# A change to a kernel

A Trainium2 kernel in raw Bass for eight cores. Each change is traced through the code before it is run; then its result is given, and at the end why.

## The inputs

From the reference program:

~~~python
D_MODEL = 1024
BATCH = 1
SEQ = 1024
DEPTH = 1
ATT_HEAD_DIM = 64
ATT_HEADS_PER_GROUP = 8
ATT_GROUPS = ((128, 1), (512, 4), (2048, 16))
ATT_N_HEADS = ATT_HEADS_PER_GROUP * len(ATT_GROUPS)
ATT_WIDTH = ATT_N_HEADS * ATT_HEAD_DIM
ATT_OUT_WIDTH = ATT_HEADS_PER_GROUP * ATT_HEAD_DIM
ATT_BLOCK = 128
ROPE_THETA = 500000.0
ROPE_DIM = ATT_HEAD_DIM // 4
HGRN_EXPAND = 128
HGRN_HEADS = D_MODEL // HGRN_EXPAND
HGRN_KEY_DIM = HGRN_EXPAND
HGRN_VAL_DIM = D_MODEL // HGRN_HEADS
HGRN_WIDTH = HGRN_HEADS * HGRN_KEY_DIM
HGRN_V_WIDTH = HGRN_HEADS * HGRN_VAL_DIM
HGRN_CHUNK = 64
N_BRANCH = 2
MIX_IN_WIDTH = 3 * ATT_WIDTH + 2 * HGRN_WIDTH + 2 * HGRN_V_WIDTH + N_BRANCH * D_MODEL
D_FF = 2816
PLE_DIM = 256
ALPHA = (2 * DEPTH) ** 0.25
BETA = (8 * DEPTH) ** -0.25
LN_EPS = 1e-5
RMS_EPS = 1e-6
kernel_name = "hybrid_dilated_attn_hgrn2_macaron_deepnorm"
_drawn_inputs = setup_inputs
def setup_inputs(seed: int = 0) -> dict:
    key = jax.random.key(seed)
    ks = jax.random.split(key, 24)
    f32 = jnp.float32
    def nrm(k, shape, scale):
        return jax.random.normal(k, shape, f32) * scale
    def gain(k, shape):
        return 1.0 + 0.05 * jax.random.normal(k, shape, f32)
    def bias(k, shape):
        return 0.02 * jax.random.normal(k, shape, f32)
    x = jax.random.normal(ks[0], (BATCH, SEQ, D_MODEL), f32)
    p = jax.random.normal(ks[1], (DEPTH, BATCH, SEQ, PLE_DIM), f32)
    start = jax.random.randint(ks[2], (BATCH, 1), 0, 4096, dtype=jnp.int32)
    positions = start + jnp.arange(SEQ, dtype=jnp.int32)[None, :]
    return {
        "x": x,
        "p": p,
        "positions": positions,
        "ffn1_w_in": nrm(ks[3], (DEPTH, D_MODEL, 2 * D_FF), D_MODEL ** -0.5),
        "ffn1_w_out": nrm(ks[4], (DEPTH, D_FF, D_MODEL), BETA * D_FF ** -0.5),
        "ln1_g": gain(ks[5], (DEPTH, D_MODEL)),
        "ln1_b": bias(ks[6], (DEPTH, D_MODEL)),
        "w_mix_in": nrm(ks[7], (DEPTH, D_MODEL, MIX_IN_WIDTH), D_MODEL ** -0.5),
        "hgrn_lb_logits": nrm(ks[8], (DEPTH + 1, HGRN_WIDTH), 0.5),
        "hgrn_norm_g": gain(ks[9], (DEPTH, HGRN_V_WIDTH)),
        "w_proj_attn": nrm(ks[10], (DEPTH, ATT_OUT_WIDTH, D_MODEL), ATT_OUT_WIDTH ** -0.5),
        "w_proj_hgrn": nrm(ks[11], (DEPTH, HGRN_V_WIDTH, D_MODEL), HGRN_V_WIDTH ** -0.5),
        "w_mix_out": nrm(ks[12], (DEPTH, D_MODEL, D_MODEL), BETA * D_MODEL ** -0.5),
        "ln2_g": gain(ks[13], (DEPTH, D_MODEL)),
        "ln2_b": bias(ks[14], (DEPTH, D_MODEL)),
        "ffn2_w_in": nrm(ks[15], (DEPTH, D_MODEL, 2 * D_FF), D_MODEL ** -0.5),
        "ffn2_w_out": nrm(ks[16], (DEPTH, D_FF, D_MODEL), BETA * D_FF ** -0.5),
        "ln3_g": gain(ks[17], (DEPTH, D_MODEL)),
        "ln3_b": bias(ks[18], (DEPTH, D_MODEL)),
        "ple_w_proj": nrm(ks[19], (DEPTH, PLE_DIM, D_MODEL), BETA * PLE_DIM ** -0.5),
        "ple_w_gate": nrm(ks[20], (DEPTH, D_MODEL, D_MODEL), D_MODEL ** -0.5),
    }
def setup_inputs(seed=0):
    import zlib
    import numpy as np
    out = dict(_drawn_inputs(seed))
    spreads = {}
    factors = {'hgrn_lb_logits': 6.108, 'hgrn_norm_g': 7.347, 'ln2_b': 2.962, 'ln3_b': 3.028}
    for name, (base, spread) in spreads.items():
        noise = np.random.default_rng([zlib.crc32(name.encode()), seed]).standard_normal(out[name].shape)
        drawn = base * np.exp(spread * noise) if base else spread * noise
        out[name] = __import__('jax').numpy.asarray(drawn.astype(out[name].dtype))
    for name, factor in factors.items():
        out[name] = (out[name] * factor).astype(out[name].dtype)
    return out
~~~

## The kernel

This version passes the check below. Parts that the changes do not touch are left out, as marked.

~~~python
import math
import numpy as np
import concourse.bass as bass
from concourse import mybir
from contextlib import ExitStack
F32 = mybir.dt.float32
F32R = mybir.dt.float32r
I32 = mybir.dt.int32
ACT = mybir.ActivationFunctionType
ALU = mybir.AluOpType
CORES = 8
P = 128
# ... lines 13 to 15 left out
DM = 1024
HALF = 512
KT = DM // P
TT = SEQ // P
D_FF = 2816
FT = D_FF // P
FFN_STEPS = FT // 2
# ... lines 23 to 27 left out
DH = 64
# ... lines 29 to 32 left out
ROPE_THETA = 500000.0
ATT_SCALE = DH ** -0.5
HEADS = 8
LEVELS = [1, 2, 4, 8, 16, 32, 64]
PLE_DIM = 256
ROPE_COLS = SEQ + ROPE_HALF
F32_BYTES = 4
# ... lines 40 to 46 stand in the diff
FIRST_UNIT = FILL_BASE - OUT_UNITS
RAW_BEFORE = 2 * FT // RAW_SLOTS
MORE_OUT = 6
RAW_RING = RAW_SLOTS + MORE_OUT
class Step:
    def __init__(self, sem):
        self.sem, self.count = sem, 0
    def after(self, eng, instruction):
        self.count += 1
        instruction.then_inc(self.sem, 1)
        eng.wait_ge(self.sem, self.count)
class Weights:
# ... lines 59 to 69 left out
        self.used = ctx.enter_context(nc.semaphore("w_used"))
    def raw_place(self, u):
        at = u - FIRST_UNIT
# ... lines 73 to 106 left out
    def done(self, eng, base, j):
        eng.wait_ge(self.used, base + j - FIRST_UNIT + 1 + SLOTS)
    def wait(self, pe, base, j):
        pe.wait_ge(self.ready, base + j - FIRST_UNIT + 1 + RAW_SLOTS)
class Core:
    pass
def product(pe, out, pairs, start=True, stop=True, onto=False):
    n = len(pairs)
    for x, (s_hi, s_lo, m_hi, m_lo) in enumerate(pairs):
        pe.matmul(out, s_hi, m_hi, start=start and x == 0, stop=False, skip_group_check=onto)
        pe.matmul(out, s_hi, m_lo, start=False, stop=False, skip_group_check=onto)
# ... lines 118 to 124 stand in the diff
            return ctx.enter_context(nc.sbuf_tensor(f"{name}_{n}", shape, dt))
        def sem(n):
            return ctx.enter_context(nc.semaphore(f"{name}_ln_{n}"))
        self.K, self.index = K, index
        self.stats = sb("stats", [P, TT, 2, 6])
        self.mean_var = sb("mean_var", [P, TT, 2])
        self.std, self.rstd, self.shift = sb("std", [P, TT]), sb("rstd", [P, TT]), sb("shift", [P, TT])
        self.eps = sb("eps", [P, 1])
        self.y = y
        self.cols = sb("cols", [P, 2, KT])
# ... lines 135 to 137 left out
        self.turned, self.y_ready, self.high_ready = (sem(n) for n in ("turned", "y_ready", "high_ready"))
        self.low_ready = sem("low_even"), sem("low_odd")
    def loads(self, sp):
        sp.dma_start(self.cols[:, :, :], self.K.ln_cols_dram[self.index, :, :, :]).then_inc(self.loaded, 16)
    def statistics(self, dve, t):
        if t == 0:
            dve.memset(self.eps[:, :], LN_EPS)
        for c in range(2):
            ins = dve.bn_stats(self.stats[:, t, c, :], self.K.acc[:, t, c * HALF:(c + 1) * HALF])
        self.step.count += 1
        ins.then_inc(self.step.sem, 1)
    def moments(self, dve, group):
        dve.wait_ge(self.step.sem, self.step.count)
        for t in range(*LN_TILES[group]):
            ins = dve.bn_aggr(self.mean_var[:, t, :], self.stats[:, t, :, :].rearrange("p a b -> p (a b)"))
        ins.then_inc(self.var_ready, 1)
    def deviations(self, act, group):
        tiles = slice(*LN_TILES[group])
        act.wait_ge(self.var_ready, group + 1)
        act.activation(self.std[:, tiles], self.mean_var[:, tiles, 1], ACT.Sqrt, bias=self.eps[:, :]).then_inc(self.std_ready, 1)
    def scales(self, dve, group):
        tiles = slice(*LN_TILES[group])
# ... lines 160 to 163 left out
    def group(self, t):
        return [t < last for _, last in LN_TILES].index(True)
    def row_scalar(self, act, t):
        acc = self.K.acc
        act.wait_ge(self.scale_ready, self.group(t) + 1)
        act.activation(acc[:, t, :], acc[:, t, :], ACT.Identity, bias=self.shift[:, t:t + 1],
                       scale=self.rstd[:, t:t + 1]).then_inc(self.xn_ready, 1)
    def row_gpsimd(self, pool, t):
        acc = self.K.acc
        pool.wait_ge(self.scale_ready, self.group(t) + 1)
        pool.tensor_scalar(acc[:, t, :], acc[:, t, :], self.rstd[:, t:t + 1], self.shift[:, t:t + 1],
                           ALU.mult, ALU.add).then_inc(self.xn_ready, 1)
    def turn(self, pe, n):
# ... lines 177 to 187 stand in the diff
        return (slice(None), n % KT, slice(first * P, last * P))
# ... lines 189 to 203 stand in the diff
        act.activation(y, turned, ACT.Identity, bias=bias, scale=gain).then_inc(self.y_ready, 1)
    def high(self, act, n):
        act.wait_ge(self.y_ready, n + 1)
        act.activation(self.K.hT_hi[self.part(n)], self.y[:, n % 4, self.width(n)], ACT.Copy).then_inc(self.high_ready, 1)
    def low(self, eng, n):
        eng.wait_ge(self.high_ready, n + 1)
        if n < KT:
            eng.tensor_copy(self.K.own_h[:, n * OWN:(n + 1) * OWN], self.y[:, n % 4, 0:OWN])
        eng.tensor_tensor(self.K.hT_lo[self.part(n)], self.y[:, n % 4, self.width(n)], self.K.hT_hi[self.part(n)].bitcast(F32),
                          ALU.subtract).then_inc(self.low_ready[n % 2], 1)
    def gpsimd(self, pool):
        for n in range(0, KT, 2):
            self.low(pool, n)
        self.row_gpsimd(pool, TT - 1)
HG_BLOCKS = 2
# ... lines 219 to 225 stand in the diff
STEPS += [("out", n) for n in range(MIXED_FROM + MIXED, OUT_UNITS)] + [("fill", n) for n in range(MIXED, FILL_UNITS)]
# ... lines 227 to 241 stand in the diff
FORM_BANK = (0, 1, 2, 0, 3, 2, 3)
OPENS = (P1, P6, P5, P7)
SUM_OF = {P5: 1, P6: 2, P7: 3, P3: 4}
LAST_PAIR = FT - 1
EARLY_PAIRS = 2
EARLY_FORM = {(0, 0): P6, (0, 1): P2, (1, 0): P5, (1, 1): P4}
X12_FORM = FORMS
# ... lines 249 to 251 left out
LATER = [(p, j) for p in range(EARLY_PAIRS, FT) for j in range(FORMS)]
# ... lines 253 to 267 left out
def out_unit(n):
    f = n % FT
    return 6 * (f // 2) + 4 + f % 2
def ffn_block(nc, K, name):
    W, ps, hT_hi, hT_lo, ident = K.W, K.ps, K.hT_hi, K.hT_lo, K.ident
    with ExitStack() as ctx:
        def sb(n, shape, dt=F32):
            return ctx.enter_context(nc.sbuf_tensor(f"{name}_{n}", shape, dt))
        def at(n, shape, place, dt=F32):
# ... lines 277 to 279 left out
        acc = K.acc
# ... lines 281 to 297 left out
        top, bottom, left, right = slice(0, KT // 2), slice(KT // 2, KT), slice(0, HALF), slice(HALF, SEQ)
        def quarter(rows, cols):
            return hT_hi[:, rows, cols], hT_lo[:, rows, cols]
# ... lines 301 to 311 left out
        def x_pieces(j, h):
# ... lines 313 to 316 left out
            return [(odd_hi[:, P1:P1 + 1, :], odd_lo[:, P1:P1 + 1, :], slice(2, 3)),
                    (x12_rest[:, 0:1, :], x12_rest[:, 1:2, :], slice(3, 4))]
# ... lines 319 to 343 left out
        tok_high, tok_ready, x_sum, x_diff = sem("tok_high"), sem("tok_ready"), sem("x_sum"), sem("x_diff")
        x_in = [sem(f"x_in{n}") for n in range(4)]
        sum_made, w_high, w_ready, product_done = sem("sum_made"), sem("w_high"), sem("w_ready"), sem("product_done")
        first_kept, p5_kept, p7_kept, left_silu, right_silu = (sem(n) for n in ("first_kept", "p5_kept", "p7_kept", "left_silu", "right_silu"))
        combined = sem("combined")
        right_step, g_left_made = sem("right_step"), sem("g_left_made")
        right_stored, left_stored = sem("right_stored"), sem("left_stored")
# ... lines 351 to 357 stand in the diff
            return p + 1 if p < EARLY_PAIRS else 3 * p - 1
        def c12_made(p):
            return p + 3 if p < EARLY_PAIRS else 3 * p
        def c21_made(p):
            return p + 3 if p < EARLY_PAIRS else 3 * p + 1
        def sums_made(p):
            return 4 * (p - EARLY_PAIRS)
# ... lines 365 to 372 left out
        def x_part(h):
            return slice(2 * h, 2 * h + 2)
        def made(eng, p, j):
            if (p, j) in PRODUCT_AT:
                eng.wait_ge(product_done, PRODUCT_AT[p, j])
        def g_cols(n):
            tiles = PASSES[n // FT]
            return slice(tiles[0] * P, (tiles[-1] + 1) * P)
        def g_place(n):
            width = g_cols(n).stop - g_cols(n).start
            first = HALF - width if n // FT == 2 else 0
            return (slice(None), n % G_SLOTS, slice(first, first + width))
# ... lines 385 to 388 left out
        def out_tiles(q, f):
            return (2, 3, 0, 1) if q == 0 and f == FT - 1 else PASSES[q]
        @block.sync
        def _(sp):
# ... lines 393 to 413 left out
            def load_g(n):
# ... lines 415 to 418 left out
                if n < FT:
                    sp.wait_ge(left_stored, 16 * (n + 1))
                elif n == FT:
                    sp.wait_ge(right_stored, 16 * FT)
                sp.dma_start(g_raw[g_place(n)], K.g_rows[n % FT, :, g_cols(n)]).then_inc(g_in[n % G_SLOTS], 16)
            def load_step(at):
                what, n = STEPS[at]
# ... lines 426 to 437 left out
            sp.dma_start(ident[:, :], K.ident_dram).then_inc(K.const_ready, 16)
            L.loads(sp)
# ... lines 440 to 446 left out
            for p in range(2 * EARLY_PAIRS, FT):
# ... lines 448 to 456 left out
            for n in range(2, 4):
                for j in (P1, P2, P4):
                    sp.wait_ge(w_ready, FORM_AT[LAST_PAIR, j])
                sp.wait_ge(sum_made, sums_made(FT))
# ... lines 461 to 466 left out
            sp.wait_ge(right_stored, 16 * FT)
            sp.wait_ge(left_stored, 16 * FT)
# ... lines 469 to 473 left out
            for at in range(RAW_RING, len(STEPS)):
                load_step(at)
                what, n = STEPS[at - MORE_OUT]
                if what == "out" and n > G_SLOTS:
                    load_g(n)
            for j in range(EARLY + RAW_SLOTS):
                W.load(sp, ATT_BASE, j)
        @block.scalar
        def _(act):
# ... lines 483 to 599 left out
            for at in range(4, len(STEPS) + EARLY):
                W.split_hi(act, FIRST_UNIT, at)
                if at < len(STEPS) and STEPS[at][0] == "out":
                    g_to_hi(STEPS[at][1])
                if at == X_AGAIN:
                    made(act, LAST_PAIR, P6)
                    act.dma_start(acc[:, :, :], K.x_dram).then_inc(acc_ready, 16)
                if at == FT - 2:
                    side.scalar(act)
                if at in DEVIATIONS:
                    L.deviations(act, DEVIATIONS[at])
                if at in ROWS:
                    L.row_scalar(act, ROWS[at])
                for part in SPREAD_AT.get(at, []):
                    L.gain_scalar(act, part)
                    L.high(act, part)
                if at in FILL_KEPT:
                    block = FILL_KEPT[at]
                    kind, index = FILL_BLOCKS[block]
                    rows = K.hg if kind == "hg" else K.gates
                    W.done(act, FIRST_UNIT, STEP_AT["fill", 4 * block + 3])
                    act.activation(rows[:, index * HALF:(index + 1) * HALF], ps[FILL_BANKS[block % 2]][:, :], ACT.Copy).then_inc(fill_free, 1)
        @block.gpsimd
        def _(pool):
# ... lines 624 to 660 left out
            for p in range(EARLY_PAIRS, FT):
# ... lines 662 to 666 left out
            for t in range(TT):
                pool.tensor_scalar(acc[:, t, :], acc[:, t, :], ALPHA, None, ALU.mult).then_inc(res_ready, 1)
            L.gpsimd(pool)
        @block.vector
        def _(dve):
# ... lines 672 to 723 left out
            def add_out(q):
                tiles = out_tiles(q, FT - 1)
                for t in tiles:
                    for c in range(2):
                        if (t, c) == (tiles[-1], 1):
                            W.done(dve, FIRST_UNIT, STEP_AT["out", (q + 1) * FT - 1])
# ... lines 730 to 733 left out
                        a = acc[:, t, c * HALF:(c + 1) * HALF]
# ... lines 735 to 785 left out
            for at in range(4, len(STEPS) + EARLY):
                W.split_lo(dve, FIRST_UNIT, at)
                if at < len(STEPS) and STEPS[at][0] == "out":
                    g_to_lo(STEPS[at][1])
                if at in SIDE_AT:
                    side.vector(dve, SIDE_AT.index(at))
                if at in ADDED:
                    add_out(ADDED[at])
                if at in STATISTICS:
                    t = STATISTICS[at]
                    dve.wait_ge(out_free, 8 if t < 4 else 12 if t < 6 else 16)
                    L.statistics(dve, t)
                if at in MOMENTS:
                    L.moments(dve, MOMENTS[at])
                if at in SCALES:
                    L.scales(dve, SCALES[at])
# ... lines 802 to 808 stand in the diff
            pe.sem_inc(W.used, SLOTS)
            pe.wait_ge(x_diff, 1)
            for _ in range(WARM_START):
                pe.matmul(ps[0][:, 0:P], zeros, zeros, start=True, stop=True)
            def early(p, row, part, half):
                pe.wait_ge(w_ready, FORM_AT[p, EARLY_FORM[row, part]])
                (s_hi, s_lo), form = w_form(p, EARLY_FORM[row, part]), EARLY_TOKENS[part, half]
# ... lines 816 to 845 left out
            def out_step(at, n):
                q, f = divmod(n, FT)
                pe.wait_ge(tok_ready, X_SPLITS + n + 1)
                s, tiles = n % G_SLOTS, out_tiles(q, f)
                for x, t in enumerate(tiles):
                    for c in range(2):
# ... lines 852 to 862 left out
                        ins = product(pe, ps[out_bank(q, t, c)][:, :], [(st_hi, st_lo, m_hi, m_lo)], start=(f == 0), stop=(f == FT - 1))
                        if (t, c) == (tiles[-1], 1):
                            ins.then_inc(W.used, 1)
                        elif f == FT - 1:
                            ins.then_inc(product_done, 1)
            def fill_step(at, n):
                if n == 0:
                    for low in L.low_ready:
                        pe.wait_ge(low, KT // 2)
                if n % 4 == 0:
                    if n < 8:
                        pe.wait_ge(out_free, 12)
                    else:
                        pe.wait_ge(fill_free, n // 4 - 1)
                kind, index = FILL_BLOCKS[n // 4]
                piece = Piece(FIRST_UNIT + at, kind, index, 0, OWN, n % 4)
                project(pe, K, piece, ps[FILL_BANKS[n // 4 % 2]]).then_inc(W.used, 1)
            pe.wait_ge(K.const_ready, 16)
            for at, (what, n) in enumerate(STEPS):
# ... lines 882 to 890 stand in the diff
        def sb(n, shape, dt=F32):
            return ctx.enter_context(nc.sbuf_tensor(f"rope_{n}", shape, dt))
        self.K, self.positions, self.angle, self.x = K, positions, K.sin, K.cos
        self.turns = K.gates[:, 0:ROPE_COLS]
        self.cols, self.freq = sb("cols", [P, 2]), sb("freq", [P, ROPE_HALF])
        self.loaded, self.ready = ctx.enter_context(nc.semaphore("rope_loaded")), ctx.enter_context(nc.semaphore("rope_ready"))
        self.setup = Step(ctx.enter_context(nc.semaphore("rope_setup")))
    def loads(self, sp):
        sp.dma_start(self.positions[:, 0:SEQ], self.K.positions_dram.broadcast_to([P, SEQ])).then_inc(self.loaded, 16)
        sp.dma_start(self.positions[:, SEQ:ROPE_COLS], self.K.own_positions_dram).then_inc(self.loaded, 16)
        sp.dma_start(self.cols[:, :], self.K.rope_cols_dram).then_inc(self.loaded, 16)
        sp.dma_start(self.freq[:, :], self.K.rope_freq_dram.broadcast_to([P, ROPE_HALF])).then_inc(self.loaded, 16)
    def vector(self, dve, part):
        angle, turns, x, after = self.angle[:, :], self.turns, self.x[:, :], self.setup.after
        if part == 0:
# ... lines 906 to 908 left out
            after(dve, dve.tensor_scalar(by_slot, by_slot, self.cols[:, 0:1], None, ALU.mult))
# ... lines 910 to 915 left out
        if part == 2:
# ... lines 917 to 920 left out
            dve.tensor_scalar(by_slot, by_slot, self.cols[:, 1:2], None, ALU.mult).then_inc(self.ready, 1)
# ... lines 922 to 936 left out
class Piece:
    def __init__(self, unit, kind, index, first, width, part=None, parts=4):
        self.unit, self.kind, self.index, self.first, self.width, self.part = unit, kind, index, first, width, part
        self.opens = part in (None, 0)
        self.closes = part in (None, parts - 1)
        self.mark = self.bank_use = self.rope = None
def number_pieces(pieces):
    use = rope = 0
# ... lines 945 to 953 left out
def spans(width):
    part = width // -(-width // HALF)
    return [(first, part) for first in range(0, width, part)]
def slab_pieces(unit, kind, index, parts=4):
    return [Piece(unit + q, kind, index, 0, OWN, q, parts) for q in range(parts)]
def project(pe, K, p, bank, third=None, tokens=None):
    W, hT_hi, hT_lo = K.W, K.hT_hi, K.hT_lo
    s = ring_slot(p.unit)
    if p.part is None:
        toks = slice(p.first, p.first + p.width)
        out = bank[:, 0:p.width]
# ... lines 965 to 974 left out
        ins = pe.matmul(out, (s_hi, s_hi, s_lo)[x % 3], (m_hi, m_lo, m_hi)[x % 3],
                        start=p.opens and x == 0, stop=p.closes and x == n - 1)
# ... lines 977 to 989 left out
PROB_TILES = [P] * 6 + [3 * RES_Q]
# ... lines 991 to 998 left out
def residue_slots(r, first, count):
    start = OWN + (RES - 1 - r) + RES * first
    return slice(start, start + RES * (count - 1) + 1, RES)
def v_tile_slots():
    tiles = {V_OWN[g]: (g, slice(0, OWN)) for g in range(GROUPS)}
    tiles[V_BEFORE] = (0, slice(OWN, 2 * OWN))
# ... lines 1005 to 1009 left out
def attention_schedule():
# ... lines 1011 to 1026 left out
    for i in range(PAIRS + 1):
        first, second = 2 * i - 2, 2 * i - 1
# ... lines 1029 to 1037 left out
        if i < PAIRS:
            for x, (kind, g) in enumerate(PAIR_UNITS):
# ... lines 1040 to 1042 left out
                for n, (at, width) in enumerate(spans(KEY_SLOTS[g])):
                    add(Piece(u, kind, (i, g), at, width))
# ... lines 1045 to 1081 left out
def attention_block(nc, K):
    W, ps, ident = K.W, K.ps, K.ident
# ... lines 1084 to 1092 left out
    with ExitStack() as ctx:
# ... lines 1094 to 1106 left out
        vT = [K.acc[:, 2, 0:KEY_SLOTS[0]], K.acc[:, 2, KEY_SLOTS[0]:KEY_SLOTS[0] + KEY_SLOTS[1]], K.acc[:, 3, :]]
        V = K.acc[:, 0:2, :].rearrange("p s (t c) -> p (s t) c", c=P)
        z, swapped = sb("z", [P, 2, HALF]), sb("swapped", [P, 2, HALF])
        prob = K.acc[:, 4:6, 0:SCORES]
        probT = K.acc[:, 6:8, 0:len(PROB_TILES) * P].rearrange("p s (t q) -> p s t q", q=P)
# ... lines 1112 to 1118 left out
        K.att_out_read, K.att_main_free = out_read, main_free
        block = K.block
        @block.sync
        def _(sp):
            sp.dma_start(mask[:, :], K.att_mask_dram).then_inc(mask_ready, 16)
            for n in range(EARLY + RAW_SLOTS, ATT_UNITS + EARLY + RAW_SLOTS):
                W.load(sp, ATT_BASE, n)
        @block.scalar
        def _(act):
            def evacuate(p):
# ... lines 1129 to 1132 left out
                if p.kind == "k":
                    if p.rope >= 2:
                        act.wait_ge(rope_done, p.rope - 1)
                    out, src = z[:, p.rope % 2, 0:p.width], bank[:, 0:p.width]
                elif p.kind == "v":
# ... lines 1138 to 1140 left out
                    out, src = vT[g][:, p.first:p.first + p.width], bank[:, 0:p.width]
# ... lines 1142 to 1145 left out
            def split(n):
                if n < ATT_UNITS + EARLY:
                    ring_split_hi(act, W, ATT_BASE + n, (main_done, DONE[ATT_BASE + n - SLOTS]) if n >= SLOTS else None)
            for n in range(EARLY, AHEAD):
                split(n)
            for what, x in ORDER:
                if what == "unit":
                    split(x + AHEAD)
# ... lines 1154 to 1179 left out
        def _(pool):
            def rotate_queries(g):
                pool.wait_ge(K.fill_free, HG_BLOCKS + g + 1)
# ... lines 1183 to 1201 left out
            for what, p in ORDER:
# ... lines 1203 to 1205 left out
                toks = slice(p.first, p.first + p.width)
                zp, sp_ = z[:, n % 2, 0:p.width], swapped[:, n % 2, 0:p.width]
# ... lines 1208 to 1215 left out
        def _(dve):
            def softmax_max(head):
# ... lines 1218 to 1220 left out
                for part, (bank, first, width) in enumerate(((SCORE_FULL, 0, SCORES_FULL), (SCORE_RES, SCORES_FULL, SCORES_RES))):
                    dve.tensor_tensor_reduce(prob[:, head % 2, first:first + width], ps[bank][:, 0:width],
                                             mask[:, first:first + width], 1.0, NEG, ALU.add, ALU.max,
# ... lines 1224 to 1227 left out
            def split(n):
                if n < ATT_UNITS + EARLY:
                    W.split_lo(dve, ATT_BASE, n)
            for n in range(EARLY, AHEAD):
                split(n)
            dve.wait_ge(mask_ready, 16)
            for what, x in ORDER:
                if what == "unit":
                    split(x + AHEAD)
                elif what == "piece" and x.rope is not None:
# ... lines 1238 to 1241 left out
                    dve.stream_shuffle(swapped[:, n % 2, 0:x.width], z[:, n % 2, 0:x.width], SWAP_ROPE_HALVES).then_inc(z_swapped, 1)
# ... lines 1243 to 1260 left out
                elif what == "values":
# ... lines 1262 to 1265 left out
                    cols = slice(x * DH, (x + 1) * DH)
                    dve.tensor_scalar(K.att_out[:, cols], ps[OUT][:, cols], inv_sum[:, x:x + 1], None, ALU.mult).then_inc(out_read, 1)
        @block.tensor
        def _(pe):
            def piece(p):
                if p.kind == "k" and p.index == (0, 2) and p.first:
                    for low in K.low_ready:
                        pe.wait_ge(low, len(LN_TILES) * KT // 2)
# ... lines 1274 to 1276 left out
            def scores(head):
                i, rows = head // 2, slice(head % 2 * DH, (head % 2 + 1) * DH)
# ... lines 1279 to 1286 left out
                pe.matmul(full[:, 0:2 * P], q[0][rows, :], k[0][rows, :], start=True, stop=True)
                for g in (1, 2):
                    pe.matmul(full[:, OWN_KEYS[g]:OWN_KEYS[g] + P], q[g][rows, :], k[g][rows, 0:OWN], start=True, stop=True)
                for r in range(RES):
                    qs = slice(r * RES_Q, (r + 1) * RES_Q)
                    pe.matmul(res[qs, 0:P], q[1][rows, qs], k[1][rows, residue_slots(r, 0, P)], start=True, stop=True)
                    ins = pe.matmul(res[qs, P:SCORES_RES], q[2][rows, qs], k[2][rows, residue_slots(r, 0, SCORES_RES - P)],
                                    start=True, stop=True)
# ... lines 1295 to 1300 stand in the diff
                    g = TURNS[t][1]
                    pe.wait_ge(q_roped, 2 * g + 2)
                    for i in range(PAIRS):
                        ins = pe.transpose(bank[:, i * P:(i + 1) * P], q_tok[:, g, i * P:(i + 1) * P], ident[:, :])
                elif TURNS[t][0] == "probs":
                    _, head, part = TURNS[t]
                    pe.wait_ge(exp_done, head + 1)
                    for n in range(4 * part, min(4 * part + 4, len(PROB_TILES))):
                        width = PROB_TILES[n]
                        ins = pe.transpose(bank[0:width, n % 4 * P:(n % 4 + 1) * P], prob[:, head % 2, n * P:n * P + width], ident[:, :])
                else:
                    _, i, part = TURNS[t]
                    for n in range(4):
                        g, slots = V_SLOTS[4 * part + n]
                        pe.wait_ge(main_free, evacuated["v", (i, g)])
                        ins = pe.transpose(bank[0:width_of(slots), n * P:(n + 1) * P], vT[g][:, slots], ident[:, :])
                ins.then_inc(turn_done, 1)
            def values(head):
# ... lines 1319 to 1326 left out
                cols = slice(head % 2 * DH, (head % 2 + 1) * DH)
                out = ps[OUT][:, head * DH:(head + 1) * DH]
                pT = probT[:, head % 2, :, :]
                for n, tile in enumerate((V_OWN[0], V_BEFORE, V_OWN[1], V_OWN[2])):
                    pe.matmul(out, pT[:, n, :], V[:, tile, cols], start=(n == 0), stop=False)
                for r in range(RES):
                    qs = slice(r * RES_Q, (r + 1) * RES_Q)
                    pe.matmul(out[qs, :], pT[:, 4, qs], V[:, v_before(1, r), cols], start=False, stop=False)
                    pe.matmul(out[qs, :], pT[:, 5, qs], V[:, v_before(2, r, 0), cols], start=False, stop=False)
                    rows = slice(0, PROB_TILES[6])
                    ins = pe.matmul(out[qs, :], pT[rows, 6, qs], V[rows, v_before(2, r, 1), cols], start=False, stop=True)
# ... lines 1338 to 1362 left out
VALUE_BLOCKS, ROUNDS, BLOCK_HEADS, ROUND_TILES = 2, 2, 4, 4
# ... lines 1364 to 1369 left out
def hgrn_schedule():
# ... lines 1371 to 1373 left out
        for part in range(2):
# ... lines 1375 to 1388 left out
    def whole(kind, index, parts, after=None):
        nonlocal unit
        for n, p in enumerate(slab_pieces(HGRN_BASE + unit, kind, index, parts)):
# ... lines 1392 to 1401 left out
        for part in range(ROUNDS):
# ... lines 1403 to 1429 left out
    for stage in range(HEADS):
        order.append(("unit", unit))
        for first, width in spans(SEQ):
            p = Piece(HGRN_BASE + unit, "f", stage, first, width)
# ... lines 1434 to 1456 left out
def hgrn_block(nc, K):
    W, ps, ident = K.W, K.ps, K.ident
# ... lines 1459 to 1464 left out
    with ExitStack() as ctx:
# ... lines 1466 to 1469 left out
        k_dec = K.acc[:, 0, 0:BEFORE]
        F, decay = K.acc[:, LENT_SLOTS, 0:BEFORE], K.acc[:, LENT_SLOTS + 1, 0:1 + BEFORE]
        F_own, keys, prods = (K.acc[:, LENT_SCAN + n, :] for n in range(LENT_LEVELS))
        Q, state = K.acc[:, LENT_SLOTS + 2, :], K.acc[:, LENT_SLOTS + 3, :].rearrange("p (h v) -> p h v", h=HEADS)
# ... lines 1474 to 1477 left out
        V_own = K.acc[:, LENT_SLOTS, :].rearrange("p (h v) -> p h v", h=HEADS)
        V_scan = [K.acc[:, 0, 0:HALF], K.acc[:, 0, HALF:DM], K.acc[:, LENT_SLOTS + 1, 0:HALF], K.acc[:, LENT_SLOTS + 1, HALF:DM],
# ... lines 1480 to 1499 left out
        def head_cols(h):
            return slice(h * P, (h + 1) * P)
# ... lines 1502 to 1507 left out
        def _(sp):
# ... lines 1509 to 1513 left out
            sp.dma_start(K.cols[:, :, :, :], K.ln_cols_dram.rearrange("i p s k -> p i s k")).then_inc(K.norm_loaded, 16)
            for n in range(EARLY + RAW_SLOTS, HGRN_UNITS):
# ... lines 1516 to 1542 left out
        def _(act):
# ... lines 1544 to 1546 left out
            def evacuate(p):
# ... lines 1548 to 1556 left out
                elif p.kind == "i":
# ... lines 1558 to 1565 left out
                    if t == 0:
                        heads = slice(BLOCK_HEADS * p.index, BLOCK_HEADS * (p.index + 1))
# ... lines 1568 to 1575 left out
            for n in range(EARLY, SLOTS):
# ... lines 1577 to 1579 left out
            for what, x in ORDER:
# ... lines 1581 to 1600 left out
                elif what == "turn" and TURNS[x][0] == "keys":
                    _, h, part = TURNS[x]
                    act.wait_ge(turn_done, x + 1)
                    tiles = slice(4 * part, min(4 * part + 4, TILES_BEFORE))
# ... lines 1605 to 1618 left out
        def _(pool):
            pool.memset(eps[:, :], RMS_EPS).then_inc(pool_ready, 1)
            pool.wait_ge(q_sig_made, 1)
            for half in range(2):
                part = slice(half * HALF, (half + 1) * HALF)
# ... lines 1624 to 1636 left out
        def _(dve):
# ... lines 1638 to 1683 left out
            for n in range(EARLY, SLOTS):
# ... lines 1685 to 1699 left out
            for what, x in ORDER:
# ... lines 1701 to 1708 left out
                elif what == "diagonal":
                    for half in range(2):
                        dve.wait_ge(level_done, half + 1)
                        step(dve.tensor_tensor(att[:, 4 * half:4 * half + 4, :], ps[LEVEL[half]][:, :].rearrange("p (c t) -> p c t", c=4),
                                               ident[:, :].unsqueeze(1).broadcast_to([P, 4, P]), ALU.mult))
# ... lines 1714 to 1733 left out
        def _(pe):
# ... lines 1735 to 1753 left out
            def values(p, bank):
                s, toks = ring_slot(p.unit), slice(p.first, p.first + OWN)
# ... lines 1756 to 1758 left out
            def turn(t):
# ... lines 1760 to 1772 left out
                for n in tiles:
                    ins = pe.transpose(bank[:, n % 4 * P:(n % 4 + 1) * P], src[:, n * P:(n + 1) * P], ident[:, :])
                ins.then_inc(turn_done, 1)
            for what, x in ORDER:
# ... lines 1777 to 1801 left out
                elif what == "state":
# ... lines 1803 to 1805 left out
                    block, cols = x // BLOCK_HEADS, slice(x % BLOCK_HEADS * P, (x % BLOCK_HEADS + 1) * P)
# ... lines 1807 to 1809 left out
                    for t in range(TILES_BEFORE):
                        ins = pe.matmul(ps[STATE][:, x % 4 * P:(x % 4 + 1) * P], keysT[:, x, t, :], V(block, t)[:, cols],
# ... lines 1812 to 1822 left out
            for h in range(HEADS):
                pe.wait_ge(normed, h + 1)
                pe.transpose(ps[TURN[h % 2]][:, h // 2 * P:(h // 2 + 1) * P], K.hgrn_out[:, head_cols(h)], ident[:, :]).then_inc(K.hgrn_turned, 1)
# ... lines 1826 to 1841 left out
OUT_USES = [len([at for at in range(len(STEPS)) if at % RAW_RING == RAW_SLOTS + s]) if s < MORE_OUT else 0 for s in range(RING)]
SPLIT_SLOTS = 2 * SLOTS
def tail_raw(K, u):
    slot = u % RING
    if slot < LENT_SLOTS:
        return K.acc[:, slot, :]
# ... lines 1848 to 1853 left out
    return K.acc[:, LENT_SLOTS + slot - MORE_SLOTS, :]
# ... lines 1855 to 1858 left out
def tail_split_lo(eng, K, u, hi, lo):
    eng.wait_ge(K.tail_hi_ready, u + 1)
    done = K.tail_lo_gpsimd if u in GPSIMD_LO else K.tail_lo_ready
    eng.tensor_tensor(lo, tail_raw(K, u), hi.bitcast(F32), ALU.subtract).then_inc(done, 1)
def tail_wait_split(eng, K, u):
    if u in GPSIMD_LO:
        eng.wait_ge(K.tail_lo_gpsimd, GPSIMD_LO.index(u) + 1)
    else:
        eng.wait_ge(K.tail_lo_ready, u + 1 - len([x for x in GPSIMD_LO if x < u]))
def tail_load(sp, K, u):
    sp.dma_start(tail_raw(K, u), K.W.dram[TAIL_BASE + u, :, :]).then_inc(K.ring_ready[u % RING], 16)
def tail_block(nc, K, out):
    ps, ident, W = K.ps, K.ident, K.W
# ... lines 1872 to 1877 left out
    with ExitStack() as ctx:
# ... lines 1879 to 1887 left out
        cols, pT = K.cols, K.pT
# ... lines 1889 to 1896 left out
        turned, T_high, T_ready = sem("turned"), sem("T_high"), sem("T_ready")
# ... lines 1898 to 1902 left out
        y_ready = sem("y_ready")
# ... lines 1904 to 1908 left out
        def half(h):
            return slice(h * HALF, (h + 1) * HALF)
        def quarter(x):
            return slice(2 * x * P, (2 * x + 2) * P)
        def four(h):
            return slice(4 * h, 4 * h + 4)
        def pair(x):
            return slice(2 * x, 2 * x + 2)
        def used(eng, what):
            eng.wait_ge(unit_used, AT[what] + 1)
        def summed(eng, n, h):
            if h == 0:
                eng.wait_ge(sums, n + 1)
            else:
                used(eng, (("hgrn", KT - 1), ("mix", KT - 1), ("out", FFN_STEPS - 1, 1), ("gate", KT - 1))[n])
# ... lines 1924 to 1968 left out
        def _(act):
# ... lines 1970 to 1974 left out
            def norm(n, banks):
# ... lines 1976 to 1980 left out
                for x in range(4):
                    act.wait_ge(xn_turned, 4 * n + x + 1)
                    for k in (2 * x, 2 * x + 1):
                        ins = act.activation(T_hi[:, k, :], ps[NORMED[n][x]][:, k % 2 * P:(k % 2 + 1) * P], ACT.Identity,
                                             bias=cols[:, n + 1, 1, k:k + 1], scale=cols[:, n + 1, 0, k:k + 1])
# ... lines 1986 to 2004 left out
            for h in range(2):
                act.wait_ge(turned, h + 1)
# ... lines 2007 to 2041 left out
        def _(pool):
# ... lines 2043 to 2046 left out
            for n, scale in enumerate((ALPHA, 2 * ALPHA)):
                pool.tensor_scalar(eye[:, n, :], ident[:, :], scale, None, ALU.mult).then_inc(eye_ready, 1)
# ... lines 2049 to 2051 left out
        def _(dve):
# ... lines 2053 to 2055 left out
            def norm(n, banks, meanwhile):
# ... lines 2057 to 2070 left out
                for x in range(4):
                    dve.wait_ge(T_high, T_parts(n) + x + 1)
                    for k in (2 * x, 2 * x + 1):
                        ins = dve.tensor_scalar(y[:, k, :], ps[NORMED[n][x]][:, k % 2 * P:(k % 2 + 1) * P], cols[:, n + 1, 0, k:k + 1],
                                                cols[:, n + 1, 1, k:k + 1], ALU.mult, ALU.add)
                    ins.then_inc(y_ready, 1)
                    dve.wait_ge(y_ready, 4 * n + x + 1)
# ... lines 2078 to 2135 left out
        def _(pe):
# ... lines 2137 to 2166 left out
            def turn(bank, src, first, tiles, done):
                for n in range(tiles):
                    ins = pe.transpose(ps[bank][:, n * P:(n + 1) * P], src[:, (first + n) * P:(first + n + 1) * P], ident[:, :])
# ... lines 2170 to 2185 left out
            turn(MERGED[0], m, 0, 4, turned)
# ... lines 2187 to 2189 left out
            turn(MERGED[1], m, 4, 4, turned)
# ... lines 2191 to 2213 left out
            for what, x in mixer_steps():
                if what == "unit" and x < LAST_OUT:
                    mixer_unit(x)
                elif what == "turn":
# ... lines 2218 to 2222 left out
                    for f in range(2):
                        ins = pe.transpose(ps[TURN[x % 2]][:, f * P:(f + 1) * P], g[:, x % 2, f * P:(f + 1) * P], ident[:, :])
# ... lines 2225 to 2235 left out
            pe.wait_ge(y_ready, KT)
            for k in range(KT):
                ins = pe.transpose(ps[FINAL[k // 4]][:, k % 4 * P:(k % 4 + 1) * P], y[:, k, :], ident[:, :])
            ins.then_inc(final_turned, 1)
            by_half("gate", GATE, KT - 2, T_parts(1), 2)
def decoder_layer(nc, drams, out):
    with ExitStack() as ctx:
        K = Core()
        K.ps = [ctx.enter_context(nc.psum_tensor(f"bank{b}", [P, HALF], F32)) for b in range(8)]
        def sb(n, shape, dt=F32):
            return ctx.enter_context(nc.sbuf_tensor(n, shape, dt))
        K.ident = sb("ident", [P, P])
        K.own_place = nc.sbuf_base
        K.own_h, K.att_out, K.hgrn_out, K.gates = sb("own_h", [P, DM]), sb("att_out", [P, ATT_OUT]), sb("hgrn_out", [P, DM]), sb("gates", [P, 2 * DM])
        assert nc.sbuf_base == K.own_place + (4 * DM + ATT_OUT) * F32_BYTES
        K.const_ready = ctx.enter_context(nc.semaphore("const_ready"))
        K.ident_dram, K.xT_dram, K.x_dram, K.pT_dram = drams["ident"], drams["xT"], drams["x"], drams["pT"]
        K.ln_cols_dram = drams["ln_cols"]
        K.positions_dram, K.own_positions_dram = drams["positions"], drams["own_positions"]
        K.rope_cols_dram, K.rope_freq_dram, K.att_mask_dram = drams["rope_cols"], drams["rope_freq"], drams["att_mask"]
        K.level_masks_dram, K.tile_valid_dram = drams["level_masks"], drams["tile_valid"]
        K.lb_logits_dram, K.norm_g_dram = drams["lb_logits"], drams["norm_g"]
        K.norm_g, K.norm_loaded = sb("norm_g", [P, HEADS]), ctx.enter_context(nc.semaphore("norm_loaded"))
        K.tail_hi_ready, K.tail_lo_ready, K.tail_lo_gpsimd = (ctx.enter_context(nc.semaphore(f"tail_{n}")) for n in ("hi_ready", "lo_ready", "lo_gpsimd"))
        K.hgrn_turned = ctx.enter_context(nc.semaphore("hgrn_turned"))
        K.ring_ready = [ctx.enter_context(nc.semaphore(f"ring_ready{s}")) for s in range(RING)]
        K.W = Weights(nc, ctx, drams["units"])
        K.acc_place = nc.sbuf_base
        K.acc = sb("acc", [P, TT, DM])
        K.g_rows = nc.dram_tensor("g_rows", [FT, P, SEQ], F32).ap()
        K.hg = K.hgrn_out
        h_place = nc.sbuf_base
        with nc.sbuf_tensor("hT_hi", [P, KT, SEQ], F32R) as K.hT_hi, nc.sbuf_tensor("hT_lo", [P, KT, SEQ], F32R) as K.hT_lo:
# ... lines 2269 to 2277 left out
            with nc.sbuf_tensor("pT", [P, PLE_DIM // P, OWN], F32) as K.pT, nc.sbuf_tensor("cols", [P, 3, 2, KT], F32) as K.cols:
                hgrn_block(nc, K)
                tail_block(nc, K, out)
def constants():
# ... lines 2282 to 2285 left out
    for h in range(2):
        for part, sign in ((0, -1.0), (1, 1.0)):
            rows = slice(h * DH + part * half, h * DH + (part + 1) * half)
# ... lines 2289 to 2293 left out
    return {
        "ident": np.eye(P, dtype=np.float32),
# ... lines 2296 to 2310 left out
    before = (RES - 1 - r)[:, None] + RES * np.arange(SCORES_RES - P)[None, :]
# ... lines 2312 to 2317 left out
def kernel(**inputs):
# ... lines 2319 to 2322 left out
    given = {n: _np.asarray(a) for n, a in inputs.items()}
    def columns(w, first, n=P):
        return w[:, first:first + n].reshape(-1, P, n).transpose(1, 0, 2).reshape(P, -1)
    def slab(w, row, first, tiles):
        width = DM // tiles
        return w[row:row + tiles * P, first:first + width].reshape(tiles, P, width).transpose(1, 0, 2).reshape(P, -1)
    units = _np.empty((UNITS, P, DM), _np.float32)
    at = 0
# ... lines 2331 to 2347 left out
    first = {"hg": 3 * att + 3 * hgrn, "q": 0, "gate": gates, "hq": 3 * att}
# ... lines 2349 to 2351 left out
    put_blocks(FILL_BLOCKS)
# ... lines 2353 to 2389 left out
    shared = {n: _np.ascontiguousarray(a) for n, a in shared.items()}
    def for_core(core):
        own = slice(core * OWN, (core + 1) * OWN)
# ... lines 2393 to 2406 left out
        return {**shared, **{n: _np.ascontiguousarray(a) for n, a in arrays.items()}}
    cores = [for_core(c) for c in range(CORES)]
    nc = _bacc.Bacc("TRN2", target_bir_lowering=False, num_devices=1)
    drams = {n: nc.dram_tensor(f"in_{n}", a.shape, _mybir.dt.from_np(a.dtype), kind="ExternalInput").ap()
             for n, a in cores[0].items()}
    out = nc.dram_tensor("out_0", (P, DM), F32, kind="ExternalOutput").ap()
    decoder_layer(nc, drams, out)
    result = _run(nc, [{f"in_{n}": a for n, a in arrays.items()} for arrays in cores], core_ids=list(range(CORES)))
    return _np.concatenate([r["out_0"] for r in result.results], axis=0).reshape(1, SEQ, DM)
~~~

## The check

Each version is built for the chip and then run in the instruction-level simulator with its race detector on. The run must end, and the outputs must be finite and agree with the reference within bounds. A version can fail by a data race, a semaphore race, a deadlock, NaN or inf, wrong values, a read of memory that it has not written, or a refusal by the build. The simulator fills memory that was never written with NaN and refuses most reads of bytes that still belong to an earlier tile.

## Change 1, to the kernel above

~~~diff
--- before.py
+++ after.py
@@ -40,7 +40,7 @@
 RAW_SLOTS = 4
 SLOTS = 4
 AHEAD = 3
-EARLY = 1
+EARLY = 2
 PASSES = ((0, 1, 2, 3), (4, 5), (6, 7))
 OUT_UNITS = len(PASSES) * FT
 FILL_BASE = 6 * (FFN_STEPS + 1)
@@ -118,7 +118,8 @@
         last = pe.matmul(out, s_lo, m_hi, start=False, stop=stop and x == n - 1, skip_group_check=onto)
     return last
 LN_TILES = ((0, 4), (4, 6), (6, 8))
-LN_BANKS = (1, 3) * KT + (1, 3, 0, 2, 4, 5, 1, 3)
+LN_BANKS = (1, 3) * KT + (3, 3, 4, 4, 5, 5, 7, 7)
+LN_SHARED = 2 * KT
 class LayerNorm:
     def __init__(self, nc, ctx, K, name, index, y):
         def sb(n, shape, dt=F32):
@@ -177,11 +178,12 @@
         K, (first, last), k = self.K, LN_TILES[n // KT], n % KT
         if k == 0:
             pe.wait_ge(self.xn_ready, last)
-        if LN_BANKS[n] in LN_BANKS[:n]:
+        if LN_BANKS[n] in LN_BANKS[:n] and (n < LN_SHARED or n % 2 == 0):
             before = max(x for x in range(n) if LN_BANKS[x] == LN_BANKS[n])
             pe.wait_ge(self.y_ready, before + 1)
         for t in range(first, last):
-            ins = pe.transpose(K.ps[LN_BANKS[n]][:, (t - first) * P:(t - first + 1) * P], K.acc[:, t, k * P:(k + 1) * P], K.ident[:, :])
+            at = self.bank_cols(n).start + (t - first) * P
+            ins = pe.transpose(K.ps[LN_BANKS[n]][:, at:at + P], K.acc[:, t, k * P:(k + 1) * P], K.ident[:, :])
         ins.then_inc(self.turned, 1)
     def part(self, n):
         first, last = LN_TILES[n // KT]
@@ -189,15 +191,19 @@
     def width(self, n):
         first, last = LN_TILES[n // KT]
         return slice(0, (last - first) * P)
+    def bank_cols(self, n):
+        width = self.width(n).stop
+        first = width if n >= LN_SHARED and n % 2 else 0
+        return slice(first, first + width)
     def gained(self, n):
         k = n % KT
-        return self.y[:, n % 4, self.width(n)], self.K.ps[LN_BANKS[n]][:, self.width(n)], self.cols[:, 0, k:k + 1], self.cols[:, 1, k:k + 1]
+        return self.y[:, n % 4, self.width(n)], self.K.ps[LN_BANKS[n]][:, self.bank_cols(n)], self.cols[:, 0, k:k + 1], self.cols[:, 1, k:k + 1]
     def wait_gained(self, eng, n):
         if n == 0:
             eng.wait_ge(self.loaded, 16)
         if n >= 4:
             eng.wait_ge(self.low_ready[n % 2], n // 2 - 1)
-        eng.wait_ge(self.turned, n + 1)
+        eng.wait_ge(self.turned, n + 2 if n >= LN_SHARED and n % 2 == 0 else n + 1)
     def gain_scalar(self, act, n):
         self.wait_gained(act, n)
         y, turned, gain, bias = self.gained(n)
@@ -219,7 +225,7 @@
 FILL_BLOCKS = [("hg", b) for b in range(HG_BLOCKS)] + [("q", g) for g in range(GROUPS)]
 FILL_UNITS = 4 * len(FILL_BLOCKS)
 FILL_BANKS = (6, 7)
-MIXED_FROM, MIXED = 54, 8
+MIXED_FROM, MIXED = 52, 13
 STEPS = [("out", n) for n in range(MIXED_FROM)]
 for n in range(MIXED):
     STEPS += [("out", MIXED_FROM + n), ("fill", n)]
@@ -227,15 +233,15 @@
 STEP_AT = {what: at for at, what in enumerate(STEPS)}
 STEP_USES = len([at for at in range(len(STEPS)) if at % RAW_RING == 0])
 assert all(len([at for at in range(len(STEPS)) if at % RAW_RING == s]) == STEP_USES for s in range(RAW_SLOTS))
-STATISTICS = {26: 0, 28: 1, 30: 2, 32: 3, 47: 4, 48: 5, 76: 6, 77: 7}
-MOMENTS = {32: 0, 48: 1, 77: 2}
-DEVIATIONS = {34: 0, 50: 1, 80: 2}
-SCALES = {35: 0, 51: 1, 78: 2}
-ROWS = {36: 0, 37: 1, 38: 2, 39: 3, 54: 4, 55: 5, 81: 6}
-TURNED_AT = {0: range(40, 48), 1: (57, 59, 61, 63, 65, 67, 69, 70), 2: (80, 80, 81, 81, 82, 82, 83, 83)}
+STATISTICS = {26: 0, 28: 1, 30: 2, 32: 3, 47: 4, 48: 5, 81: 6, 82: 7}
+MOMENTS = {32: 0, 48: 1, 82: 2}
+DEVIATIONS = {34: 0, 50: 1, 85: 2}
+SCALES = {35: 0, 51: 1, 83: 2}
+ROWS = {36: 0, 37: 1, 38: 2, 39: 3, 53: 4, 54: 5, 86: 6}
+TURNED_AT = {0: range(40, 48), 1: (57, 59, 61, 63, 65, 67, 69, 71), 2: KT * (len(STEPS) - 1,)}
 TURNS_AT = {at: [KT * group + k for k, x in enumerate(steps) if x == at] for group, steps in TURNED_AT.items() for at in steps}
-SPREAD_AT = {at + AHEAD: parts for at, parts in TURNS_AT.items()}
-FILL_KEPT = {65: 0, 73: 1, 81: 2, 85: 3, 86: 4}
+SPREAD_AT = {min(at + AHEAD, len(STEPS) + EARLY - 1): parts for at, parts in TURNS_AT.items()}
+FILL_KEPT = {63: 0, 71: 1, 79: 2, 85: 3, 87: 4}
 WARM_START, WARM_NORM = 19, 11
 P1, P6, P5, P2, P7, P3, P4 = range(7)
 FORMS = 7
@@ -351,7 +357,7 @@
         g_in = [sem(f"g_in{s}") for s in range(G_SLOTS)]
         acc_ready, res_ready, out_free, fill_free = (sem(n) for n in ("acc_ready", "res_ready", "out_free", "fill_free"))
         L = LayerNorm(nc, ctx, K, name, 0, y)
-        K.fill_free, K.low_ready = fill_free, L.low_ready
+        K.fill_free, K.y_ready, K.low_ready = fill_free, L.y_ready, L.low_ready
         side = RopeTables(nc, ctx, K, positions)
         block = K.block
         def u_made(p):
@@ -802,7 +808,7 @@
                 for part in SPREAD_AT.get(at - 1, []):
                     if part >= KT or part % 2:
                         L.low(dve, part)
-            for part in SPREAD_AT[len(STEPS)]:
+            for part in SPREAD_AT[len(STEPS) + EARLY - 1]:
                 L.low(dve, part)
         @block.tensor
         def _(pe):
@@ -882,9 +888,11 @@
                 W.wait(pe, FIRST_UNIT, at)
                 (out_step if what == "out" else fill_step)(at, n)
                 for part in TURNS_AT.get(at, []):
+                    if part >= LN_SHARED and LN_BANKS[part] in FILL_BANKS:
+                        pe.wait_ge(fill_free, len(FILL_BLOCKS) - 1)
                     L.turn(pe, part)
 X_AGAIN = 9
-ADDED = {FT + 1: 0, 2 * FT + 1: 1, 76: 2}
+ADDED = {FT + 1: 0, 2 * FT + 1: 1, 81: 2}
 SIDE_AT = [8, 12, 16]
 class RopeTables:
     def __init__(self, nc, ctx, K, positions):
@@ -1295,6 +1303,9 @@
                 ins.then_inc(score_done, 1)
             def turn(t):
                 bank = ps[TURN[t % 2]]
+                if t == 0:
+                    pe.wait_ge(K.y_ready, len(LN_TILES) * KT)
+                    pe.wait_ge(K.fill_free, len(FILL_BLOCKS))
                 if t >= 2:
                     pe.wait_ge(turn_free[t % 2], t // 2)
                 if TURNS[t][0] == "q":
~~~

### Trace

1. The diff, hunk by hunk.
 - `EARLY` goes from 1 to 2, so two attention units are split inside the FFN loops, and SP loads six there.
 - `LN_BANKS` for parts 16 to 23 becomes 3,3,4,4,5,5,7,7. `LN_SHARED` = 16, and `bank_cols` gives the half of the bank.
 - `turn`, `gained` and `wait_gained` use those halves and counts.
 - `MIXED_FROM, MIXED` become 52, 13, which reorders `STEPS`.
 - The tables `STATISTICS` to `FILL_KEPT` and `ADDED` move. Group 2 turns all fall at the last step.
 - `K.y_ready` is new. The final DVE low loop takes the new key.
 - PE adds a `fill_free` wait before bank 7 turns, and attention `turn(0)` adds two waits.

2. `STEPS` by hand. FT = 22 and OUT_UNITS = 66, with 20 fills. Steps 0..51 are out 0..51. Steps 52..77 alternate out 52+n and fill n for n = 0..12. Step 78 is out 65, and steps 79..85 are fills 13..19. The length is 86 as before, so `STEP_USES` (86 = 8*10 + 6, nine uses for slots 0..3) still holds, and so do `OUT_USES`. The ACT and DVE loops run at = 4..87.

3. Spread keys. Group 0 gives 43..50 and group 1 gives 60..74. Group 2 gives min(85+3, 87) = 87. DVE reads `SPREAD_AT.get(at - 1)`; at = 87 looks at key 86, which is absent, and the loop after it uses key 87. Each low therefore runs exactly once.

4. Does fill 0 now come too early? It runs at step 53 and waits for four lows on each parity. Part 7 is turned at 47, gained by ACT at 50 and made low by DVE at 51. DVE at 51 also does `SCALES`, fed by ACT's `DEVIATIONS` at 50, whose moments come from DVE at 48. `split_lo` of 51 needs only unit 47. Nothing there needs step 53, so the wait ends. Pool and DVE both increment the even semaphore, but part 8 is turned at 57, behind this wait, so a count of four can only mean Pool's four lows.

5. Group 1. `ROWS` 53 and 54 wait for scale 2 from DVE 51. `turn(8)` at 57 waits for xn_ready 6. ACT reaches row 54 needing only unit 50 used. This is satisfiable.

6. Fill blocks. Fill 3 is at 59, fill 7 at 67, fill 11 at 75, fill 15 at 81 and fill 19 at 85. They are kept at 63, 71, 79, 85 and 87. Fill 8 (at 69) wants fill_free 1, fill 12 (at 77) wants 2, and fill 16 (at 82) wants 3. ACT gives these at 63, 71 and 79, before PE needs them. Block 4 goes into bank 6 after block 2 has been copied out.

7. The end of the FFN. Out 65 is step 78. `add_out(2)` on DVE at 81 waits for unit 78, and statistics follow at 81 and 82 behind `out_free` 16. `MOMENTS` is at 82. `SCALES` at 83 waits for ACT's `DEVIATIONS` at 85. Can ACT reach 85 while DVE stands at 83? `split_hi` 85 reuses the slot of unit 81, and DVE has already split 81, 82 and 83, so PE can finish unit 81. Fill 16 at 82 needs fill_free 3, which ACT gave at 79. No cycle forms. Row 6 is at ACT 86, and row 7 on Pool waits for scale 3.

8. The last turns. PE finishes fill 19, then `turn(16)` waits for xn_ready 8 and y_ready 16 (bank 3 was last used by part 15). Parts 18 and 20 take banks 4 and 5 for the first time in LN. Any out-pass contents there were read by DVE before the group 2 scales, which xn_ready 8 follows.
 - Part 22 takes bank 7. The added wait is `len(FILL_BLOCKS) - 1` = 4, which is block 3, the last bank 7 block, kept at ACT 85. ACT does not need PE's turns until 87, so PE is not stuck.

9. Could PE write half a bank while ACT reads the other half? The Trainium skill's PSUM page makes that a collision on a bank and quadrant even at disjoint columns. Even parts wait for `n + 2`: part 16 wants turned 18, after both halves of bank 3. Odd parts want n + 1, here 18 for part 17. Turns increment in order on PE. The collision is shut out. Width is 256, so odd halves use columns 256..511, inside one bank. The transposes do not accumulate onto one another, so cleared bits cost nothing.

10. The y ring. Part 16 reuses slot 0 after part 12 and waits for even count 7 (0,2,..,12). Part 20 wants 9, so low 16 must be done; DVE does it after `split_lo` 87, whose high half ACT made before starting the spread. ACT gains 16..19 without new lows beyond 15, and then DVE keeps pace. No deadlock arises.

11. Units 86 and 87. Their splits need units 82 and 83 used, and PE uses both before any group 2 turn. Attention splits start at `range(EARLY, AHEAD)` = 2 only. Units 2 and 3 reuse slots 84 and 85 with no listed wait for n < SLOTS. ACT has already passed `W.done` for step 85 at 87, before any attention instruction. For HGRN, attention splits n < ATT_UNITS + 2, and x + 3 reaches both. SP loads end at ATT_UNITS + 5, and HGRN starts at 6. The ranges join up.

12. PE entering attention. Splits 86 and 87 are made before ACT reads banks 3,4,5,7 and copies bank 6, so a piece may run during those reads. Which banks do pieces write? The constants are left out. Banks 0 and 2 (if used by the last out pass) were read before xn_ready 8, and bank 1's part 14 is covered by y_ready 16, so banks 0, 1 and 2 are clear. The new `turn(0)` waits, y_ready 24 and fill_free 5, cover the other five. Scores need rotated queries, which come through turns. The printed lines agree with main pieces in the first three banks.

13. Do early pieces read unfinished hT? The second half of (0, 2) still waits for `len(LN_TILES) * KT // 2` = 12 lows per parity, all 24. Tiles 4 and 5 come from lows up to 15, on DVE at 75, ahead of `split_lo` 86. DVE is strict FIFO according to the Trainium skill's PSUM page, so the ready count of unit 86 follows those lows.

14. Memory reuse. `probT` in acc 6:8 is written only after later PE turns, hence after PE's group 2 transposes. `K.y_ready` comes from the same LayerNorm context as `K.low_ready`, which attention already uses across the blocks. `K.gates` takes q at 79, long after the rope parts at 8, 12 and 16.

15. Weighing. No printed line fails. The riskiest access is PE writing attention banks while ACT still reads banks 3 to 7; the `turn(0)` waits close the turn banks, and main pieces rest on banks not printed. The even-part wait of `n + 2` closes the shared-bank collision. The forecast is a pass, with a data race at the handover as the main remaining risk.

Verdict before the run: it passes the check (chance of passing: 80 in 100).

### Result

The version passed the check. It also gave the right result on a Trainium2 chip.

## Why change 1 passed

A near version failed with a data race:

~~~text
PsumBankConflict: PSUM bank conflict (core 0): PE WRITE(bank6) and the earlier Activation READ(bank6) both use PSUM bank 6, partitions 0-31, and nothing orders them: the earlier instruction is Activation instruction #489 and engine PE is only synchronized with Activation instructions through #488.
Prior Instruction I-1944 : ACT Activation wait:S[w_used]>=90 out=[dt.float32@gates_set+1024:[[2048, 128], [1, 512]]] in=[dt.float32@bank6_set:[[512, 128], [1, 512]], 0, 1, 0] func=ActivationFunctionType.Copy  update:S[ffn1_fill_free]++1
[cut]
~~~

From that version to this one:

~~~diff
--- before.py
+++ after.py
@@ -1306,4 +1306,5 @@
                 if t == 0:
                     pe.wait_ge(K.y_ready, len(LN_TILES) * KT)
+                    pe.wait_ge(K.fill_free, len(FILL_BLOCKS))
                 if t >= 2:
                     pe.wait_ge(turn_free[t % 2], t // 2)
~~~

The riskiest point is the handover from the FFN to attention. At its last trip, 87, the scalar engine makes `split_hi` 87, then the gains and highs of parts 16 to 23, and only then the `FILL_KEPT` copy of block 4 out of bank 6.

With `EARLY = 2`, attention units 0 and 1 are already split before that copy, so the tensor engine can be ahead of it. `pe.wait_ge(K.y_ready, len(LN_TILES) * KT)`, a wait for 24, proves the gains done. It says nothing about the copy queued behind them.

The near version lacked only `pe.wait_ge(K.fill_free, len(FILL_BLOCKS))`. Its message fits exactly: the scalar read waits `w_used>=90`, that is step 85 + 1 + 4, writes `gates_set+1024` (q block index 2) and increments `ffn1_fill_free`. The tensor engine was synchronized through #488; the copy is #489. The wait for 5 covers it.

The message names bank 6; that the writer is `turn(1)` is likely, since `TURN` is not printed. In the earlier kernel, with `EARLY = 1`, attention unit 1 was split after the copy, which likely ordered it.

The rule is the checker's message; the Trainium skill's PSUM page likewise forbids two engines in one bank and quadrant together. The near version on a chip: not run.

The trace in hindsight. The forecast was right. Step 12 decided it: it saw splits 86 and 87 precede the copy of bank 6 and named the waits for `y_ready` 24 and `fill_free` 5 as the cover. That is the fault the near version shows.

Step 12's placing of main pieces in banks 0, 1 and 2 rested on constants left out, as it said. For this version, the pass shows that no bank access conflicted in the simulator; it does not show the placing itself. The separate chip run gave the right result, but it does not show the order of bank accesses. No second fault was named.

To carry over. When a change lets a later phase's weights be split before the earlier phase's last PSUM reads, check each bank the later phase writes against the last read queued on the other engine. A count from an instruction ahead of that read does not cover it.
